# A change to a kernel

A Trainium2 kernel in raw Bass. Each change is traced through the code before it is run; then its result is given, and at the end why.

## The inputs

From the reference program:

~~~python
D_MODEL = 1024
BATCH = 1
SEQ = 512
DEPTH = 2
N_A = DEPTH // 2
N_B = DEPTH - N_A
HEAD_DIM = 64
MEM_LEN = 256
N_MEM_HEADS = 4
MEM_WIDTH = N_MEM_HEADS * HEAD_DIM
MIX_WIDTH = D_MODEL - MEM_WIDTH
CONV_CH = MIX_WIDTH
CONV_WIDTH = 31
N_FOX_HEADS = MIX_WIDTH // HEAD_DIM
D_FF = 2816
FFN_CONV_WIDTH = 3
BLOCK_Q = 128
RMS_EPS = 1e-6
LN_EPS = 1e-5
ROPE_THETA = 10000.0
N_SB_HEADS = D_MODEL // (2 * HEAD_DIM)
N_DSA_HEADS = D_MODEL // (2 * HEAD_DIM)
N_IDX_HEADS = 4
IDX_DIM = 64
DSA_TOPK_MAX = 256
N_DIFF_HEADS = D_MODEL // (2 * HEAD_DIM)
DIFF_DIM = HEAD_DIM
D_FF_2 = ((-(-8 * D_MODEL // 3)) + 255) // 256 * 256
SB_W = N_SB_HEADS * HEAD_DIM
DSA_W = N_DSA_HEADS * HEAD_DIM
EVEN_SPLITS = (SB_W, SB_W, SB_W, DSA_W, HEAD_DIM, HEAD_DIM, N_IDX_HEADS * IDX_DIM, IDX_DIM, N_IDX_HEADS)
EVEN_IN = sum(EVEN_SPLITS)
EVEN_OUT = SB_W + DSA_W
DIFF_W = N_DIFF_HEADS * 2 * DIFF_DIM
N_EVEN = (DEPTH + 1) // 2
N_ODD = DEPTH // 2
ALPHA = (2 * DEPTH) ** 0.25
def setup_inputs(seed=0):
    out = dict(first_inputs(seed))
    for name, value in second_inputs(seed + 1).items():
        if name != "x":
            out[name + "_2"] = value
    return out
def setup_inputs(seed=0):
    import zlib
    import numpy as np
    out = dict(_drawn_inputs(seed))
    spreads = {}
    factors = {'b_glu': 3.468,
     'ln_b': 3.742,
     'g_kv': 2.741,
     'g_mem': 8.0,
     'b_mod_2': 4.014,
     'lam_q1_2': 6.522,
     'lam_k1_2': 5.073,
     'lam_q2_2': 4.9,
     'lam_k2_2': 8.0,
     'subln_g_2': 22.841,
     'b_dw_f': 3.641}
    for name, (base, spread) in spreads.items():
        noise = np.random.default_rng([zlib.crc32(name.encode()), seed]).standard_normal(out[name].shape)
        drawn = base * np.exp(spread * noise) if base else spread * noise
        out[name] = jnp.asarray(drawn.astype(out[name].dtype))
    for name, factor in factors.items():
        out[name] = (out[name] * factor).astype(out[name].dtype)
    return out
~~~

## The kernel

This version passes the check below. Parts that the changes do not touch are left out, as marked.

~~~python
import itertools
import math
from contextlib import ExitStack
import concourse.bass as bass
from concourse import mybir
F32 = mybir.dt.float32
F32R = mybir.dt.float32r
B16 = mybir.dt.bfloat16
I32 = mybir.dt.int32
ACT = mybir.ActivationFunctionType
ALU = mybir.AluOpType
AX = mybir.AxisListType
P = 128
D = 1024
KD = D // P
SEQ = 512
QT = SEQ // P
MEM = 256
DH = 64
# ... lines 20 to 31 left out
LN_EPS = 1e-5
# ... lines 33 to 43 left out
MOD_STRIP = 1024
MOD_PARTS = 12
GROUP = 32
# ... lines 47 to 50 left out
def build(nc, a, out):
    ctx = ExitStack()
    with ctx:
        def sb(name, shape, dt=F32, where=ctx):
            return where.enter_context(nc.sbuf_tensor(name, shape, dt))
        xT = sb("xT", [P, KD, SEQ])
# ... lines 57 to 59 left out
        ident = sb("ident", [P, P])
        ident16 = sb("ident16", [P, P], B16)
        ones = sb("ones", [P, P])
        mean_of = sb("mean_of", [P, P])
        causal = sb("causal", [P, P])
        causal16 = sb("causal16", [P, P], B16)
        before = sb("before", [P, P])
# ... lines 67 to 73 left out
        acc = sb("acc", [P, SEQ])
        accq = sb("accq", [P, SEQ])
        rstd = sb("rstd", [P, SEQ])
        tmpA = sb("tmpA", [P, 4, SEQ])
# ... lines 78 to 89 left out
        rstd_col = small[:, 12:16]
# ... lines 91 to 95 left out
        mod_plus = sb("mod_plus", [P, 96])
# ... lines 97 to 113 left out
        row_of, rows = {}, 0
        for name, v in vectors:
            row_of[name] = rows
            rows += v.shape[0]
        VT = -(-rows // P)
        cols = sb("cols", [P, VT * P])
        with ExitStack() as side:
# ... lines 121 to 126 stand in the diff
            keep = sb("keep", [P, 2, 1280], F32, side)
            stick_w = sb("stick_w", [P, 2, 1280], F32, side)
            suffix = sb("suffix", [P, 2, 3 * P], F32, side)
        sb("side", [P, 2 * KD * SEQ])
        with ExitStack() as main:
            tok_n012 = sb("tok_n012", [P, 3, D], F32, main)
            tok_mem0 = sb("tok_mem0", [P, D], F32, main)
            tok_n3 = sb("tok_n3", [P, D], F32, main)
            sb("tokens_end", [P, 2, D], F32, main)
# ... lines 136 to 160 left out
            gate = sb("gate", [P, SEQ], F32, main)
# ... lines 162 to 172 left out
        with ExitStack() as main:
            difQ = sb("difQ", [P, 8, SEQ], F32, main)
            difK = sb("difK", [P, 8, SEQ], F32, main)
            difV = sb("difV", [P, QT, D], F32, main)
# ... lines 177 to 182 stand in the diff
        def col(name, k):
            k = k + row_of[name]
            return cols[:, k:k + 1] if isinstance(k, int) else cols[:, bass.ds(k, 1)]
        def one_col(t, k):
            return t[:, k:k + 1] if isinstance(k, int) else t[:, bass.ds(k, 1)]
        def at(t, k, lo=0, hi=SEQ):
            return t[:, k, lo:hi] if isinstance(k, int) else t[:, bass.ds(k, 1), lo:hi].rearrange("p a n -> p (a n)")
        def span(t, lo, n):
            return t[:, :, lo:lo + n] if isinstance(lo, int) else t[:, :, bass.ds(lo, n)]
        class Signal:
            made = []
            def __init__(self, name, engine):
                self.sem = ctx.enter_context(nc.semaphore(name))
                self.count = START
                self.engine = engine
                Signal.made.append(self)
            def reserve(self, n):
                first = self.count
                self.count += n
                return first
        def sem(name):
            return ctx.enter_context(nc.semaphore(name))
        tensor_done, scalar_done, vector_done = sem("tensor_done"), sem("scalar_done"), sem("vector_done")
        eps_in = sem("eps_in")
        constants_in, vectors_in, first_vectors_in, tables_in = sem("constants_in"), sem("vectors_in"), sem("first_vectors_in"), sem("tables_in")
        x_in, mem_in = [sem("x_in%d" % t) for t in range(QT)], [sem("mem_in%d" % t) for t in range(2)]
        vectors_turned, columns_taken = sem("vectors_turned"), sem("columns_taken")
# ... lines 210 to 216 stand in the diff
        rows_landed = [sem("rows_landed0"), sem("rows_landed1")]
        gate_stored = sem("gate_stored")
        gate_kept = nc.dram_tensor("gate_kept", (FOX, SEQ), F32).ap()
        scaled, normed, gate_ready = Signal("scaled", "dve"), Signal("normed", "dve"), Signal("gate_ready", "dve")
        heads_taken, rows_in = Signal("heads_taken", "act"), Signal("rows_in", "pe")
        summed, sums_in, turned_heads = Signal("summed", "pe"), Signal("sums_in", "pe"), Signal("turned_heads", "pe")
        logits_in, turned_in, value_in = Signal("logits_in", "pe"), Signal("turned_in", "pe"), Signal("value_in", "pe")
        stick_z, stick_sum, stick_pv = Signal("stick_z", "pe"), Signal("stick_sum", "pe"), Signal("stick_pv", "pe")
        index_in, spread_out = Signal("index_in", "pe"), Signal("spread_out", "pe")
        plains, means = Signal("plains", "act"), Signal("means", "act")
# ... lines 227 to 232 left out
        squares, roots, highs = Signal("squares", "act"), Signal("roots", "act"), Signal("highs", "act")
        swapped, gates = Signal("swapped", "act"), Signal("gates", "act")
        ff_pre, ff_silu, ff_high = Signal("ff_pre", "act"), Signal("ff_silu", "act"), Signal("ff_high", "act")
        staged, exp_in, turned_act = Signal("staged", "act"), Signal("exp_in", "act"), Signal("turned_act", "act")
        stick_keep, stick_wt, relus = Signal("stick_keep", "act"), Signal("stick_wt", "act"), Signal("relus", "act")
        sparse_values, sparse_keys = Signal("sparse_values", "act"), Signal("sparse_keys", "act")
        values_read, values_turned = Signal("values_read", "act"), Signal("values_turned", "pe")
        sums_added, acc_ready, inverted = Signal("sums_added", "dve"), Signal("acc_ready", "dve"), Signal("inverted", "dve")
        rotated, glu_done, ff_scaled = Signal("rotated", "dve"), Signal("glu_done", "dve"), Signal("ff_scaled", "dve")
# ... lines 242 to 247 stand in the diff
                if s.engine == name:
                    eng.sem_inc(s.sem, START)
        class NoErrands:
            def tensor(self, pe, st):
                pass
            def scalar(self, act, st):
                pass
            def vector(self, dve, st):
                pass
# ... lines 257 to 259 left out
        class Strip:
# ... lines 261 to 271 left out
            def load(self, sp):
                to = raw[:, self.slot, 0:self.size].rearrange("p (k c) -> p k c", k=self.kt)
                sp.wait_ge(weights_low.sem, START + self.n - 1)
                for lo, hi, src in self.pieces:
                    sp.dma_start(to[:, :, lo:hi], src).then_inc(raw_landed[self.slot], 16)
# ... lines 277 to 298 left out
        def split_high(act, n):
# ... lines 300 to 302 left out
            act.wait_ge(raw_landed[st.slot], st.all_landed)
            if n >= SLOTS:
                act.wait_ge(tile_done.sem, Strip.made[n - SLOTS].tiles[-1].done)
# ... lines 306 to 326 left out
        class Run:
# ... lines 328 to 350 left out
            def multiply_gated(self, pe, pair, srcH, srcL, gate):
# ... lines 352 to 355 left out
                def high(tile, k):
                    dst, operands = into[tile]
                    pe.matmul(dst, *operands(wH, srcH, k), start=(k == order[0]), stop=False)
# ... lines 359 to 413 left out
        def columns(w, lo, n, k0=0, kt=KD):
            return span(w.rearrange("(k p) c -> p k c", p=P)[:, k0:k0 + kt, :], lo, n)
        def plain(w, lo=0, k0=0, kt=KD):
# ... lines 417 to 419 left out
        class Gate:
            def __init__(self, signal_high, signal_low, tiles, first=0):
                self.signal_high, self.signal_low, self.first, self.tiles = signal_high, signal_low, first, tiles
                self.high0, self.low0 = signal_high.reserve(tiles), signal_low.reserve(tiles)
            def high(self, pe, k):
                if 0 <= k - self.first < self.tiles:
                    pe.wait_ge(self.signal_high.sem, self.high0 + k - self.first + 1)
# ... lines 427 to 429 left out
        class Take:
            lag = 1
            def attach(self, run):
                self.run = run
# ... lines 434 to 447 left out
            def scalar_take(self, act, s, st):
                for tile in st.tiles:
                    self.scalar_tile(act, tile)
            def vector_take(self, dve, s, st):
                for tile in st.tiles:
                    self.vector_tile(dve, tile)
# ... lines 454 to 459 left out
        class TakeCopy(Take):
            def __init__(self, dst, scale=1.0):
                self.dst, self.scale = dst, scale
            def scalar_take(self, act, s, st):
                tile = st.tiles[0]
                act.wait_ge(tile_done.sem, tile.done)
                act.activation(self.dst[:, 2 * s, :], ps[:, tile.bank, :], ACT.Copy, scale=self.scale).then_inc(bank_read[tile.bank].sem, 1)
            def vector_take(self, dve, s, st):
                tile = st.tiles[1]
                dve.wait_ge(tile_done.sem, tile.done)
                dve.tensor_scalar(self.dst[:, 2 * s + 1, :], ps[:, tile.bank, :], self.scale, None, ALU.mult).then_inc(bank_read[tile.bank].sem, 1)
        class TakeByScalar(Take):
            def __init__(self, dst, n=SEQ, first=0, scale=1.0):
                self.dst, self.n, self.first, self.scale = dst, n, first, scale
# ... lines 474 to 478 left out
            def __init__(self, dst, scale=lambda s: 1.0):
                self.dst, self.scale = dst, scale
# ... lines 481 to 485 left out
            def __init__(self, dst):
                self.dst = dst
# ... lines 488 to 502 left out
            def __init__(self, dst, root):
                self.dst, self.root = dst, root
# ... lines 505 to 514 left out
            def __init__(self, layer):
                self.layer = layer
            def scalar_take(self, act, s, st):
                tile = st.tiles[0]
                act.wait_ge(tile_done.sem, tile.done)
                act.activation(memV[:, 2 * self.layer:2 * self.layer + 2, :], ps[:, tile.bank, 0:2 * MEM].rearrange("p (t c) -> p t c", t=2),
                               ACT.Copy).then_inc(bank_read[tile.bank].sem, 1)
        class TakeRope(Take):
            lag = 2
            def __init__(self, dst, scale=lambda f: 1.0):
                self.dst, self.scale = dst, scale
            def attach(self, run):
                self.run = run
                tiles = sum(len(st.tiles) for st in run.strips)
                self.swap0, self.turned0 = swapped.reserve(tiles), rotated.reserve(tiles)
# ... lines 530 to 550 left out
        class TakeSparse(TakeRope):
            ROPED = {(0, 0): 0, (1, 0): 1, (1, 1): 2}
            def attach(self, run):
                self.run = run
                self.swap0, self.turned0 = swapped.reserve(3), rotated.reserve(3)
                self.read0, self.keys0 = values_read.reserve(1), sparse_keys.reserve(1)
# ... lines 557 to 576 left out
        class TakeResidual(Take):
            def __init__(self, gain=None, then=None, norm=None, aside=None, step0=0):
                self.gain, self.then, self.norm, self.aside, self.step0 = gain, then, norm, aside, step0
            def attach(self, run):
# ... lines 581 to 587 left out
            def scalar_take(self, act, s, st):
# ... lines 589 to 594 left out
                for tile in st.tiles:
                    k, x = 2 * s + tile.f, xT[:, 2 * s + tile.f, :]
                    act.wait_ge(bank_read[tile.bank].sem, tile.read)
                    act.wait_ge(sums_added.sem, self.added0 + s - 1)
                    act.activation(tmpA[:, tile.slot, :], x, ACT.Square).then_inc(squares.sem, 1)
# ... lines 600 to 602 left out
            def vector_take(self, dve, s, st):
                for tile in st.tiles:
                    t, x = ps[:, tile.bank, :], xT[:, 2 * s + tile.f, :]
                    dve.wait_ge(tile_done.sem, tile.done)
                    if self.gain is None:
                        dve.tensor_tensor(x, t, x, ALU.add).then_inc(bank_read[tile.bank].sem, 1)
                    else:
                        g = self.gain + 2 * s + tile.f
                        dve.scalar_tensor_tensor(x, t, mod_plus[:, g:g + 1], x, ALU.mult, ALU.add).then_inc(bank_read[tile.bank].sem, 1)
# ... lines 612 to 615 left out
                first, second = st.tiles
                if self.then == "sums":
# ... lines 618 to 624 left out
                    if s == self.folded - 1:
                        dve.drain().then_inc(acc_ready.sem, 1)
                if s == 0:
                    dve.wait_ge(squares.sem, self.square0 + 2)
                    last = dve.tensor_tensor(accq[:, :], tmpA[:, first.slot, :], tmpA[:, second.slot, :], ALU.add)
                else:
                    dve.wait_ge(squares.sem, self.square0 + 2 * s + 1)
                    dve.tensor_tensor(accq[:, :], accq[:, :], tmpA[:, first.slot, :], ALU.add)
                    dve.drain()
                    dve.wait_ge(squares.sem, self.square0 + 2 * s + 2)
                    last = dve.tensor_tensor(accq[:, :], accq[:, :], tmpA[:, second.slot, :], ALU.add)
                last.then_inc(sums_added.sem, 1)
                if self.then == "split":
                    for tile in st.tiles:
                        k = 2 * s + tile.f
                        x, mine = xT[:, k, :], hH[:, k, :].bitcast(F32)
                        dve.wait_ge(highs.sem, self.gate.high0 + k + 1)
                        if self.norm is None:
                            dve.tensor_tensor(hL[:, k, :], x, mine, ALU.subtract).then_inc(lows.sem, 1)
# ... lines 644 to 649 stand in the diff
                self.gate0, self.glu0 = gates.reserve(len(run.strips)), glu_done.reserve(len(run.strips))
            def scalar_take(self, act, s, st):
                value, gate_in = st.tiles
                act.wait_ge(tile_done.sem, gate_in.done)
                act.wait_ge(glu_done.sem, self.glu0 + s - 1)
                act.activation(tmpA[:, s % 2, :], ps[:, gate_in.bank, :], ACT.Sigmoid, bias=col("b_glu", s + NCONV)
                               ).then_inc(gates.sem, 1)
            def vector_take(self, dve, s, st):
                value, gate_in = st.tiles
                dve.wait_ge(gates.sem, self.gate0 + s + 1)
                dve.sem_inc(bank_read[gate_in.bank].sem, 1)
                dve.scalar_tensor_tensor(conv_v[:, s, :], ps[:, value.bank, :], col("b_glu", s),
                                         tmpA[:, s % 2, :], ALU.add, ALU.mult).then_inc(bank_read[value.bank].sem, 1)
                dve.drain().then_inc(glu_done.sem, 1)
        class TakeForget(Take):
            def attach(self, run):
                self.run = run
                self.logged0, self.ready0 = gates.reserve(1), gate_ready.reserve(1)
            def scalar_tile(self, act, tile):
                act.wait_ge(bank_read[tile.bank].sem, tile.read)
# ... lines 670 to 675 left out
                act.activation(tmpA[0:FOX, 1, :], tmpA[0:FOX, 0, :], ACT.Ln, bias=1.0).then_inc(gates.sem, 1)
            def vector_tile(self, dve, tile):
                dve.wait_ge(tile_done.sem, tile.done)
                dve.tensor_tensor(gate[0:FOX, :], ps[0:FOX, tile.bank, :], rstd[0:FOX, :], ALU.mult
                                  ).then_inc(bank_read[tile.bank].sem, 1)
# ... lines 681 to 687 left out
        class TakeFF(Take):
            def __init__(self, first, conv=None):
                self.first, self.conv = first, conv
            def attach(self, run):
# ... lines 692 to 698 left out
            def weight(self, tap, s, f):
# ... lines 700 to 780 left out
            def __init__(self, first=0, tiles=KD):
                self.first, self.tiles = first, tiles
                self.gate = Gate(highs, lows, tiles, first)
            def tensor(self, pe):
                pass
            def scalar(self, act):
                pass
            def vector(self, dve):
                pass
        def whole(k, n=SEQ):
            return (tmpA if k < 4 else tmpB)[:, k % 4, 0:n]
        def sum_quarters(pe, bank, weight, src, start, stop):
            for g in range(QT):
                last = pe.matmul(ps[GROUP * g:GROUP * g + GROUP, bank, 0:P], weight[:, 0:GROUP], src[:, g * P:g * P + P], start=start, stop=stop)
            return last
        def spread_quarters(pe, bank, src, row=0):
# ... lines 797 to 800 left out
        quarter_mean, quarter_square = rstd[:, 0:P], rstd[:, P:2 * P]
        quarter_std, quarter_inv, quarter_var = rstd[:, 2 * P:3 * P], rstd[:, 3 * P:4 * P], accq[:, 0:P]
# ... lines 803 to 806 left out
        def fetch_root(act):
            act.activation(spare, eps_ln, ACT.Sqrt)
        class LateRoot(Parts):
            def __init__(self, take, columns=False):
                self.take, self.gate, self.columns = take, take.gate, columns
                self.summed0, self.root0 = summed.reserve(2 if columns else 1), roots.reserve(2 if columns else 1)
                self.inverted0 = inverted.reserve(1)
# ... lines 814 to 834 left out
        class NormParts(Parts):
# ... lines 836 to 846 left out
            def tensor(self, pe):
# ... lines 848 to 853 left out
                if self.bname:
                    for tile in last:
                        pe.wait_ge(bank_read[tile.bank].sem, tile.read)
                        done = sum_quarters(pe, 6, mean_of, xT[:, KD - 2 + tile.f, :], False, tile.f == 1)
                    done.then_inc(summed.sem, 1)
                for tile in last:
                    pe.wait_ge(squares.sem, self.take.square0 + KD - 1 + tile.f)
                    done = sum_quarters(pe, 7, mean_of, tmpA[:, tile.slot, :], False, tile.f == 1)
# ... lines 862 to 939 left out
            def __init__(self):
                stages.append(self)
            def tensor(self, pe):
                pass
            def scalar(self, act):
                pass
            def vector(self, dve):
                pass
# ... lines 948 to 954 left out
            def tensor(self, pe):
                self.prepare.tensor(pe)
                for n, run in enumerate(self.runs):
                    run.multiply(pe, self.sourceH, self.sourceL, self.prepare.gate if n == 0 else None)
            def scalar(self, act):
                self.prepare.scalar(act)
                for run in self.runs:
                    run.take.scalar(act)
            def vector(self, dve):
                self.prepare.vector(dve)
                for run in self.runs:
                    run.take.vector(dve)
# ... lines 967 to 1008 left out
            def __init__(self, pairs):
                self.order = [p.out for p in pairs]
                self.high0, self.low0 = highs.reserve(len(pairs)), lows.reserve(len(pairs))
            def high(self, pe, k):
                if k in self.order:
                    pe.wait_ge(highs.sem, self.high0 + self.order.index(k) + 1)
# ... lines 1015 to 1018 left out
            def __init__(self, *gates):
                self.gates, self.gate = gates, self
            def high(self, pe, k):
                for g in self.gates:
                    g.high(pe, k)
# ... lines 1024 to 1224 left out
            def __init__(self, norm, pairs):
                super().__init__(pairs)
                self.norm = norm
# ... lines 1228 to 1281 left out
            def high(self, act, n):
                act.wait_ge(normed.sem, self.normed0 + n + 1)
                act.activation(gH[:, n, :], difK[:, n, :], ACT.Copy).then_inc(highs.sem, 1)
# ... lines 1285 to 1330 left out
            def __init__(self, forget, mixed, first):
                self.forget, self.mixed, self.first = forget, mixed, first
# ... lines 1333 to 1343 left out
            def __init__(self, tiles, arrived, first):
                self.tiles, self.arrived, self.first = tiles, arrived, first
                self.root0, self.normed0 = roots.reserve(len(tiles)), normed.reserve(len(tiles))
# ... lines 1347 to 1361 left out
            def __init__(self, tokens):
                self.tokens = tokens
                self.turned0 = turned_heads.reserve(KD)
                self.high0, self.low0 = highs.reserve(KD), lows.reserve(KD)
# ... lines 1366 to 1389 left out
            def __init__(self):
                self.turned0, self.taken0 = turned_heads.reserve(KD), heads_taken.reserve(KD)
                self.turned = self.turned0 + KD
# ... lines 1393 to 1399 left out
            def take(self, act, k):
                act.wait_ge(turned_heads.sem, self.turned0 + k + 1)
                act.activation(xT[:, k, :], ps[:, 6 + k % 2, :], ACT.Copy).then_inc(heads_taken.sem, 1)
        class MemTurn:
            def __init__(self, tokens, raw_turn):
                self.tokens, self.raw_turn = tokens, raw_turn
                self.turned0 = turned_heads.reserve(KD // 2)
                self.high0, self.low0 = highs.reserve(KD // 2), lows.reserve(KD // 2)
# ... lines 1408 to 1434 left out
            def __init__(self):
                self.summed0 = mod_summed.reserve(MOD_PARTS)
                self.formed0, self.turned0 = mod_formed.reserve(4 * MOD_PARTS), mod_turned.reserve(MOD_PARTS)
                self.rows0, self.taken0 = mod_rowed.reserve(MOD_PARTS), mod_taken.reserve(MOD_PARTS)
# ... lines 1439 to 1489 left out
            def __init__(self, modulation, first, parts):
                self.modulation, self.first, self.parts = modulation, first, parts
                self.adds, self.forms, self.turns, self.settles, self.biases = {}, {}, {}, {}, set()
# ... lines 1493 to 1670 left out
        class ConvGate(Parts):
            def __init__(self, norm, pairs):
                self.norm, self.pairs, self.gate = norm, pairs, self
            def high(self, pe, k):
# ... lines 1675 to 1682 left out
            def scalar(self, act):
                self.norm.scalar(act)
            def vector(self, dve):
                self.norm.vector(dve)
        class Opening(Stage):
# ... lines 1688 to 1703 left out
            def side(self, pe):
# ... lines 1705 to 1707 left out
            def tensor(self, pe):
# ... lines 1709 to 1712 left out
                side = self.side(pe)
# ... lines 1714 to 1821 left out
        class Angles:
            def __init__(self):
                self.ready0, self.made0 = angles_in.reserve(1), tables_made.reserve(1)
# ... lines 1825 to 1842 left out
            def vector_step(self, dve, n):
# ... lines 1844 to 1862 left out
                if n == 6:
                    dve.wait_ge(tables_made.sem, self.made0 + 1)
# ... lines 1865 to 1868 left out
            def scalar_step(self, act, n):
                if n == 5:
                    act.wait_ge(angles_in.sem, self.ready0 + 1)
# ... lines 1872 to 1874 left out
        class Choose:
            ROUNDS = TOPK // 8
            def __init__(self, sparse, strips):
                self.sparse, self.units = sparse, [(h, qt) for h in range(IDX) for qt in range(1, QT)]
                n = len(self.units)
                self.index0, self.relu0, self.used0 = index_in.reserve(n), relus.reserve(n), scored.reserve(n)
# ... lines 1881 to 1887 stand in the diff
                if i == 2:
                    pe.wait_ge(values_read.sem, self.sparse.read0 + 1)
                    for t in range(QT):
                        last = pe.transpose(ps[:, 7, t * P:t * P + P], angle[:, 0, t * P:t * P + P], ident[:, :])
# ... lines 1892 to 1895 left out
                for n in self.scored_in.get(i, ()):
# ... lines 1897 to 1900 left out
                    lo, seen = h % 2 * DH, (qt + 1) * P
# ... lines 1902 to 1919 left out
            def vector(self, dve, st):
# ... lines 1921 to 1924 left out
                for n in self.scored_in.get(i, ()):
# ... lines 1926 to 1928 left out
                    weight, to = spV[:, qt, DH + h:DH + h + 1], chosen[:, qt, 0:seen]
                    if h == 0:
                        dve.tensor_scalar(to, angle[:, n % 4, 0:seen], weight, None, ALU.mult).then_inc(scored.sem, 1)
                    else:
                        dve.scalar_tensor_tensor(to, angle[:, n % 4, 0:seen], weight, to, ALU.mult, ALU.add).then_inc(scored.sem, 1)
# ... lines 1934 to 1958 left out
        class Stick(Stage):
# ... lines 1960 to 1978 left out
            def logits(self, pe, i):
# ... lines 1980 to 1982 left out
                for k, f in self.FIRST.items():
# ... lines 1984 to 1989 left out
                    for h in range(2):
                        lo = h * DH
# ... lines 1992 to 1997 left out
            def sums(self, pe, i, h):
# ... lines 1999 to 2012 left out
            def values(self, pe, i):
# ... lines 2014 to 2019 left out
                for k in range(QT):
# ... lines 2021 to 2023 left out
                    for h in range(2):
                        lo = i * P + h * DH
# ... lines 2026 to 2036 left out
            def take_high(self, act, i):
                act.wait_ge(stick_pv.sem, self.pv0 + i + 1)
                act.activation(gH[:, i, :], ps[:, self.bank(i), :], ACT.Copy).then_inc(highs.sem, 1)
            def scalar(self, act):
                fetch_table(act, ACT.Softplus)
                for i in range(self.PAIRS):
# ... lines 2043 to 2048 left out
                    for h in range(2):
                        for part, (lo, hi) in enumerate(((0, SEQ), (SEQ, 1280))):
                            act.wait_ge(stick_sum.sem, self.sum0 + 4 * i + 2 * h + part + 1)
                            act.activation(stick_w[:, h, lo:hi], self.z(h)[:, lo:hi], ACT.Exp).then_inc(stick_wt.sem, 1)
# ... lines 2053 to 2064 left out
            def take_low(self, dve, i):
                dve.wait_ge(highs.sem, self.gate.high0 + i + 1)
                dve.tensor_tensor(gL[:, i, :], ps[:, self.bank(i), :], gH[:, i, :].bitcast(F32), ALU.subtract).then_inc(lows.sem, 1)
            def vector(self, dve):
# ... lines 2069 to 2073 left out
                    self.choose.rounds(dve, 2)
                self.choose.rounds(dve, Choose.ROUNDS)
                self.choose.finish(dve)
# ... lines 2077 to 2110 stand in the diff
                    if n % 2:
                        sp.wait_ge(turned_act.sem, self.act0 + n // 2 + 1)
                    else:
                        sp.wait_ge(turned_dve.sem, self.dve0 + n // 2 + 1)
                    sp.dma_start(out[0][t * P:t * P + P, h * 512:h * 512 + 512], tok_out[:, t, h * 512:h * 512 + 512]).then_inc(out_written, 16)
                sp.wait_ge(out_written, 16 * KD)
# ... lines 2117 to 2134 left out
        opening.norm = ConvNorm(opening.conv)
# ... lines 2136 to 2138 left out
        def conv_ff(l, residual, last, aside=None):
            FeedForward(LateRoot(residual), lambda t: pairs_of(a["w_up"][l], t * P, a["w_up"][l], FF + t * P), a["w_down"][l], last, conv=l,
                        aside=aside, errands=ModulationShare(modulation, l * MOD_PARTS // 2, MOD_PARTS // 2))
        residual = TakeResidual(then="split", norm=("g_ffn", 0))
# ... lines 2143 to 2145 left out
        last = TakeResidual(then="split")
# ... lines 2147 to 2152 left out
        ahead = Run("A", 2, KD, lambda s: strip_of(w_b, CONV) if s == 0 else strip_of(w, 0),
                    TakeScaled(lambda s, f: (q_mem1 if s == 0 else foxK)[:, f, :], lambda s: SCALE if s == 0 else 1.0),
                    gain=lambda s: of_kv if s else of_q)
# ... lines 2156 to 2161 left out
        rest = Run("A", 5, KD, lambda s: strip_of(w_b if order[s][0] == "q" else w, order[s][1] * STRIP),
                   TakeScaled(lambda s, f: (foxQ if order[s][0] == "q" else foxK)[:, 2 * order[s][1] + f, :],
                              lambda s: SCALE if order[s][0] == "q" else 1.0),
                   gain=lambda s: of_q if order[s][0] == "q" else of_kv)
# ... lines 2166 to 2179 left out
        mixed = Mixed([mem_pair(q_mem1[:, p, :], 1, p, 6 + p, made(ahead, 0, p)) for p in range(2)] + [fox_pair(p) for p in range(6)],
                      (3, 5), (rest,), pace=22, values_ready=fox_values_ready)
        rows, fox_mixed = GateRows(forget.take, mixed, 2), mixed
        use_banks(*range(RING))
        residual = TakeResidual(then="split", norm=("g_ffn", KD))
        Products(Gates(mixed.gate), Run("A", 4, KD, plain(a["w_out"][1]), residual), source=heads)
        last = TakeResidual(then="squares")
        conv_ff(1, residual, last)
        def modulate(l, chunk):
            return 48 * l + KD * chunk
# ... lines 2190 to 2206 left out
        for run in even_runs:
# ... lines 2208 to 2215 left out
        mixed = Mixed([sparse_pair(p) for p in range(4)], (1, 3, 5), values_ready=sparse_values_ready)
        mixed.before.append((stick_wt, stick.wt0 + 4 * stick.PAIRS))
        residual, last = TakeResidual(modulate(0, 2), "sums"), TakeResidual(modulate(0, 5), "sums")
# ... lines 2219 to 2242 left out
        def dif_values_ready(pe):
            for st in dif_values.strips:
                for tile in st.tiles:
# ... lines 2246 to 2255 stand in the diff
            while n:
                m = min(n, P - r0 % P)
                k = r0 - row_of[name]
# ... lines 2259 to 2262 left out
        def _(sp):
            for t in range(QT):
                sp.dma_start(tok_x[:, t, :], a["x"][0][t * P:t * P + P, :]).then_inc(x_in[t], 16)
            for to, src in first_vector_loads:
                sp.dma_start(to, src).then_inc(first_vectors_in, 16)
# ... lines 2268 to 2275 left out
        def _(pool):
# ... lines 2277 to 2298 left out
            for to, src in vector_loads:
                pool.dma_start(to, src).then_inc(vectors_in, 16)
            pool.dma_start(rope_const, a["rope_const"]).then_inc(tables_in, 16)
            pool.dma_start(gate_bias[0:FOX, :], a["b_f"].rearrange("(h o) -> h o", o=1)).then_inc(tables_in, 16)
            pool.dma_start(cosT[:, :].bitcast(I32), a["positions_2"][0].partition_broadcast(P)).then_inc(tables_in, 16)
            for n, name in enumerate(("lam_q1_2", "lam_k1_2", "lam_q2_2", "lam_k2_2")):
                pool.dma_start(lams[:, n, :], a[name][0].partition_broadcast(P)).then_inc(tables_in, 16)
            pool.wait_ge(turned_heads.sem, opening.raw_turn.turned)
            modulation.load(pool, 0, MOD_PARTS // 2)
            rows.load(pool)
# ... lines 2309 to 2314 stand in the diff
            barriers = 0
            for n, stage in enumerate(stages):
                if n and stage.apart:
# ... lines 2318 to 2362 left out
~~~

## The check

Each version is built for the chip and then run in the instruction-level simulator with its race detector on. The run must end, and the outputs must be finite and agree with the reference within bounds. A version can fail by a data race, a semaphore race, a deadlock, NaN or inf, wrong values, a read of memory that it has not written, or a refusal by the build. The simulator fills memory that was never written with NaN and refuses most reads of bytes that still belong to an earlier tile.

## Change 1, to the kernel above

~~~diff
--- before.py
+++ after.py
@@ -121,6 +121,8 @@
             hH = sb("hH", [P, KD, SEQ], F32R, side)
             hL = sb("hL", [P, KD, SEQ], F32R, side)
         with ExitStack() as side:
+            yT = sb("yT", [P, KD, SEQ], F32, side)
+        with ExitStack() as side:
             qS = sb("qS", [P, 2, SEQ], F32, side)
             kS = sb("kS", [P, 2, SEQ], F32, side)
         with ExitStack() as side:
@@ -177,6 +179,14 @@
             pick_mean = sb("pick_mean", [P, 8, 32], F32, main)
         with ExitStack() as main:
             tok_out = sb("tok_out", [P, QT, D], F32, main)
+            sb("out_end", [P, KD, SEQ], F32, main)
+            affine_rows = sb("affine_rows", [P, D], F32, main)
+            affine_high = sb("affine_high", [P, D], F32R, main)
+            affine = sb("affine", [P, D], F32R, main)
+            moment_high = sb("moment_high", [P, P], F32R, main)
+            moments = sb("moments", [P, P], F32R, main)
+            row_sets = sb("row_sets", [P, GROUP], F32, main)
+            row_marks = sb("row_marks", [P, 4], F32, main)
         ps = ctx.enter_context(nc.psum_tensor("ps", [P, 8, SEQ], F32))
         angle = probsT[:, :, :, :].rearrange("p a b n -> p (a b) n")
         ff_tmp = tmpB[:, 2:4, :]
@@ -210,7 +220,7 @@
         raw_landed = [sem("raw_landed0"), sem("raw_landed1")]
         mod_landed = [sem("mod_landed%d" % u) for u in range(MOD_SLOTS)]
         mod_free = [sem("mod_free%d" % u) for u in range(MOD_SLOTS)]
-        out_written = sem("out_written")
+        out_written, affine_in = sem("out_written"), sem("affine_in")
         weights_high, weights_low = Signal("weights_high", "act"), Signal("weights_low", "dve")
         bank_read = [Signal("bank_read%d" % b, "pool") for b in range(RING)]
         tile_done = Signal("tile_done", "pe")
@@ -242,6 +252,9 @@
         parts, lows = Signal("parts", "dve"), Signal("lows", "dve")
         ff_conv, ff_prod, ff_low = Signal("ff_conv", "dve"), Signal("ff_prod", "dve"), Signal("ff_low", "dve")
         max_in, turned_dve, head_out = Signal("max_in", "dve"), Signal("turned_dve", "dve"), Signal("head_out", "dve")
+        weighted, affine_split = Signal("weighted", "act"), Signal("affine_split", "act")
+        weighted_last, variance_in, moments_in = Signal("weighted_last", "dve"), Signal("variance_in", "dve"), Signal("moments_in", "dve")
+        affine_made, std_turned = Signal("affine_made", "dve"), Signal("std_turned", "pe")
         stick_suffix, scored = Signal("stick_suffix", "dve"), Signal("scored", "dve")
         def start_signals(eng, name):
             for s in Signal.made:
@@ -644,6 +657,77 @@
                         else:
                             dve.scalar_tensor_tensor(hL[:, k, :], x, col(self.norm[0], self.norm[1] + k), mine, ALU.mult, ALU.subtract
                                                      ).then_inc(lows.sem, 1)
+        class TakeLast(TakeResidual):
+            def __init__(self, gain, weight):
+                super().__init__(gain)
+                self.weight = weight
+            def attach(self, run):
+                self.run = run
+                self.square0, self.added0 = squares.reserve(KD), sums_added.reserve(KD // 2)
+                self.weighted0, self.last0, self.ready0 = weighted.reserve(KD - 1), weighted_last.reserve(1), acc_ready.reserve(1)
+                self.split0, self.made0 = affine_split.reserve(1), affine_made.reserve(1)
+            def scalar_take(self, act, s, st):
+                if s == 1:
+                    act.wait_ge(affine_in, 16 * 2 * QT)
+                    act.activation(affine_high[:, :], affine_rows[:, :], ACT.Copy).then_inc(affine_split.sem, 1)
+                if s == KD // 2 - 1:
+                    fetch_root(act)
+                for tile in st.tiles:
+                    k, x = 2 * s + tile.f, xT[:, 2 * s + tile.f, :]
+                    act.wait_ge(bank_read[tile.bank].sem, tile.read)
+                    act.wait_ge(sums_added.sem, self.added0 + s - 1)
+                    act.activation(tmpA[:, tile.slot, :], x, ACT.Square).then_inc(squares.sem, 1)
+                    if k < KD - 1:
+                        act.activation(yT[:, k, :], x, ACT.Copy, scale=col(self.weight[0], self.weight[1] + k)).then_inc(weighted.sem, 1)
+            def take(self, dve, s, tile):
+                k = 2 * s + tile.f
+                dve.wait_ge(tile_done.sem, tile.done)
+                dve.scalar_tensor_tensor(xT[:, k, :], ps[:, tile.bank, :], mod_plus[:, self.gain + k:self.gain + k + 1], xT[:, k, :],
+                                         ALU.mult, ALU.add).then_inc(bank_read[tile.bank].sem, 1)
+                dve.drain()
+            def vector_take(self, dve, s, st):
+                first, second = st.tiles
+                if s == 0:
+                    self.mark_rows(dve)
+                self.take(dve, s, first)
+                if s == KD // 2 - 1:
+                    dve.tensor_tensor(acc[:, :], acc[:, :], xT[:, KD - 2, :], ALU.add)
+                    dve.drain().then_inc(acc_ready.sem, 1)
+                    dve.wait_ge(squares.sem, self.square0 + KD - 1)
+                    dve.tensor_tensor(accq[:, :], accq[:, :], tmpA[:, first.slot, :], ALU.add)
+                    dve.drain().then_inc(sums_added.sem, 1)
+                    self.take(dve, s, second)
+                    dve.tensor_scalar(yT[:, KD - 1, :], xT[:, KD - 1, :], col(self.weight[0], self.weight[1] + KD - 1), None, ALU.mult
+                                      ).then_inc(weighted_last.sem, 1)
+                    return
+                self.take(dve, s, second)
+                if s == 0:
+                    dve.tensor_tensor(acc[:, :], xT[:, 0, :], xT[:, 1, :], ALU.add)
+                    dve.wait_ge(squares.sem, self.square0 + 2)
+                    dve.tensor_tensor(accq[:, :], tmpA[:, first.slot, :], tmpA[:, second.slot, :], ALU.add)
+                else:
+                    dve.tensor_tensor(acc[:, :], acc[:, :], xT[:, 2 * s, :], ALU.add)
+                    dve.drain()
+                    dve.tensor_tensor(acc[:, :], acc[:, :], xT[:, 2 * s + 1, :], ALU.add)
+                    dve.wait_ge(squares.sem, self.square0 + 2 * s + 2)
+                    dve.tensor_tensor(accq[:, :], accq[:, :], tmpA[:, first.slot, :], ALU.add)
+                    dve.drain()
+                    dve.tensor_tensor(accq[:, :], accq[:, :], tmpA[:, second.slot, :], ALU.add)
+                dve.drain().then_inc(sums_added.sem, 1)
+                if s == 1:
+                    dve.wait_ge(affine_split.sem, self.split0 + 1)
+                    dve.scalar_tensor_tensor(affine[:, :], affine_high[:, :].bitcast(F32), row_marks[:, 3:4], affine_rows[:, :],
+                                             ALU.mult, ALU.add).then_inc(affine_made.sem, 1)
+            def mark_rows(self, dve):
+                dve.tensor_reduce(row_sets[:, :], ident[:, :].rearrange("p (g q) -> p q g", g=QT), AX.X, ALU.add)
+                dve.drain()
+                dve.tensor_reduce(row_marks[:, 0:1], row_sets[:, 0:3], AX.X, ALU.add, negate=True)
+                dve.tensor_reduce(row_marks[:, 1:2], row_sets[:, 3:6], AX.X, ALU.add)
+                dve.tensor_reduce(row_marks[:, 2:3], row_sets[:, 2:4], AX.X, ALU.add, negate=True)
+                dve.tensor_tensor(row_marks[:, 3:4], row_sets[:, 0:1], row_sets[:, 5:6], ALU.add)
+                dve.drain()
+                dve.tensor_scalar(row_marks[:, 3:4], row_marks[:, 3:4], -1.0, None, ALU.mult)
+                dve.drain()
         class TakeGlu(Take):
             def attach(self, run):
                 self.run = run
@@ -1881,7 +1965,7 @@
                 self.turn0, self.values0 = values_turned.reserve(1), sparse_values.reserve(1)
                 self.order = {st.n: i for i, st in enumerate(strips)}
                 self.scored_in = {2: range(0, n // 2), 3: range(n // 2, n)}
-                self.rounds_in = {4: 1, 5: 1, 6: 2, 7: 2, 8: 2, 9: 2}
+                self.rounds_in = {4: 1, 5: 1, 6: 2, 7: 2, 8: 2, 9: 1}
                 self.rounds_left = self.ROUNDS - sum(self.rounds_in.values())
             def tensor(self, pe, st):
                 i = self.order[st.n]
@@ -2077,34 +2161,105 @@
                 self.take_low(dve, self.PAIRS - 1)
         class Output(Stage):
             apart = False
-            def __init__(self, norm):
+            STATS = 7
+            def __init__(self, take):
                 super().__init__()
-                self.norm = norm
+                self.take = take
                 self.turn0, self.act0, self.dve0 = turned_heads.reserve(KD), turned_act.reserve(QT), turned_dve.reserve(QT)
+                self.summed0, self.square0, self.mean0 = summed.reserve(2), squares.reserve(1), means.reserve(1)
+                self.variance0, self.root0, self.moment0 = variance_in.reserve(1), roots.reserve(1), moments_in.reserve(1)
+                self.std0, self.inverse0 = std_turned.reserve(1), inverted.reserve(1)
+                tiles = [t for st in take.run.strips for t in st.tiles]
+                self.last_tile = tiles[-1]
+                self.blocks = [(6, None)] + [(t.bank, t) for t in tiles[2:]] + [(self.STATS, None)]
+            def load(self, pool, mixed):
+                pool.wait_ge(value_in.sem, mixed.value0 + len(mixed.units))
+                pool.memset(affine_rows[:, :], 0.0)
+                pool.drain()
+                for t in range(QT):
+                    for lo, name in ((GROUP * t, "ln_ffn_g_2"), (GROUP * t + 3, "ln_ffn_b_2")):
+                        pool.dma_start(affine_rows[lo:lo + 3, :], a[name][1].partition_broadcast(3)).then_inc(affine_in, 16)
+            def add_quarters(self, pe, lo, src, start, stop):
+                for g in range(QT):
+                    last = pe.matmul(ps[GROUP * g:GROUP * g + GROUP, self.STATS, lo:lo + P], mean_of[:, 0:GROUP], src[:, g * P:g * P + P],
+                                     start=start, stop=stop, skip_group_check=True)
+                return last
+            def turn(self, pe, n):
+                h, t = n // QT, n % QT
+                bank, tile = self.blocks[n]
+                if tile is not None:
+                    pe.wait_ge(bank_read[bank].sem, tile.read)
+                for k in range(4):
+                    pe.matmul(ps[:, bank, k * P:k * P + P], yT[:, 4 * h + k, t * P:t * P + P], ident[:, :], start=(k == 0), stop=True,
+                              is_transpose=True, skip_group_check=True)
+            def correct(self, pe, n):
+                h, t = n // QT, n % QT
+                rows = slice(GROUP * t, GROUP * t + GROUP)
+                pe.matmul(ps[:, self.blocks[n][0], :], moments[rows, :], affine[rows, h * 512:h * 512 + 512], start=False, stop=True,
+                          skip_group_check=True).then_inc(turned_heads.sem, 1)
             def tensor(self, pe):
-                self.norm.tensor(pe)
-                for n in range(KD):
-                    h, t = n // QT, n % QT
-                    if n >= 4:
-                        pe.wait_ge(turned_act.sem, self.act0 + (n - 3) // 2)
-                        pe.wait_ge(turned_dve.sem, self.dve0 + (n - 2) // 2)
-                    for k in range(4):
-                        if t == 0:
-                            self.norm.gate.high(pe, 4 * h + k)
-                        last = pe.transpose(ps[:, n % 4, k * P:k * P + P], xT[:, 4 * h + k, t * P:t * P + P], ident[:, :])
-                    last.then_inc(turned_heads.sem, 1)
+                take = self.take
+                pe.wait_ge(acc_ready.sem, take.ready0 + 1)
+                self.add_quarters(pe, 0, acc, True, False)
+                pe.wait_ge(sums_added.sem, take.added0 + KD // 2)
+                self.add_quarters(pe, P, accq, False, False)
+                pe.wait_ge(bank_read[self.last_tile.bank].sem, self.last_tile.read)
+                self.add_quarters(pe, 0, xT[:, KD - 1, :], False, True).then_inc(summed.sem, 1)
+                pe.wait_ge(weighted.sem, take.weighted0 + 4)
+                self.turn(pe, 0)
+                pe.wait_ge(squares.sem, take.square0 + KD)
+                self.add_quarters(pe, P, tmpA[:, self.last_tile.slot, :], False, True).then_inc(summed.sem, 1)
+                for n in range(1, 4):
+                    self.turn(pe, n)
+                pe.wait_ge(roots.sem, self.root0 + 1)
+                pe.transpose(ps[:, self.STATS, 2 * P:3 * P], quarter_std, ident[:, :]).then_inc(std_turned.sem, 1)
+                pe.wait_ge(affine_made.sem, take.made0 + 1)
+                pe.wait_ge(moments_in.sem, self.moment0 + 1)
+                for n in range(4):
+                    self.correct(pe, n)
+                pe.wait_ge(weighted.sem, take.weighted0 + KD - 1)
+                pe.wait_ge(weighted_last.sem, take.last0 + 1)
+                for n in range(4, KD):
+                    if n == KD - 1:
+                        pe.wait_ge(inverted.sem, self.inverse0 + 1)
+                    self.turn(pe, n)
+                    self.correct(pe, n)
             def scalar(self, act):
-                self.norm.scalar(act)
+                act.wait_ge(summed.sem, self.summed0 + 1)
+                act.activation(quarter_square, ps[:, self.STATS, 0:P], ACT.Square).then_inc(squares.sem, 1)
+                act.activation(quarter_mean, ps[:, self.STATS, 0:P], ACT.Copy, scale=row_marks[:, 0:1]).then_inc(means.sem, 1)
+                act.wait_ge(variance_in.sem, self.variance0 + 1)
+                act.activation(quarter_std, quarter_var, ACT.Sqrt).then_inc(roots.sem, 1)
+                act.wait_ge(inverted.sem, self.inverse0 + 1)
                 for n in range(1, KD, 2):
                     h, t = n // QT, n % QT
                     act.wait_ge(turned_heads.sem, self.turn0 + n + 1)
-                    act.activation(tok_out[:, t, h * 512:h * 512 + 512], ps[:, n % 4, :], ACT.Copy).then_inc(turned_act.sem, 1)
+                    act.activation(tok_out[:, t, h * 512:h * 512 + 512], ps[:, self.blocks[n][0], :], ACT.Copy, scale=rstd_col[:, t:t + 1]
+                                   ).then_inc(turned_act.sem, 1)
             def vector(self, dve):
-                self.norm.vector(dve)
+                mixed = accq[:, P:2 * P]
+                dve.wait_ge(squares.sem, self.square0 + 1)
+                dve.wait_ge(summed.sem, self.summed0 + 2)
+                dve.tensor_tensor(quarter_var, ps[:, self.STATS, P:2 * P], quarter_square, ALU.subtract)
+                dve.drain()
+                dve.tensor_scalar(quarter_var, quarter_var, 0.0, LN_EPS, ALU.max, ALU.add).then_inc(variance_in.sem, 1)
+                dve.wait_ge(means.sem, self.mean0 + 1)
+                dve.wait_ge(roots.sem, self.root0 + 1)
+                dve.scalar_tensor_tensor(mixed, quarter_std, row_marks[:, 1:2], quarter_mean, ALU.mult, ALU.add)
+                dve.drain()
+                dve.tensor_copy(moment_high[:, :], mixed)
+                dve.drain()
+                dve.scalar_tensor_tensor(moments[:, :], moment_high[:, :].bitcast(F32), row_marks[:, 2:3], mixed, ALU.mult, ALU.add
+                                         ).then_inc(moments_in.sem, 1)
+                dve.wait_ge(std_turned.sem, self.std0 + 1)
+                stds = ps[:, self.STATS, 2 * P:3 * P].rearrange("p (t q) -> p t q", t=QT)[:, :, 0]
+                dve.reciprocal(rstd_col, stds)
+                dve.drain().then_inc(inverted.sem, 1)
                 for n in range(0, KD, 2):
                     h, t = n // QT, n % QT
                     dve.wait_ge(turned_heads.sem, self.turn0 + n + 1)
-                    dve.tensor_copy(tok_out[:, t, h * 512:h * 512 + 512], ps[:, n % 4, :]).then_inc(turned_dve.sem, 1)
+                    dve.tensor_scalar(tok_out[:, t, h * 512:h * 512 + 512], ps[:, self.blocks[n][0], :], rstd_col[:, t:t + 1], None, ALU.mult
+                                      ).then_inc(turned_dve.sem, 1)
             def store(self, sp):
                 for n in range(KD):
                     h, t = n // QT, n % QT
@@ -2246,10 +2401,11 @@
                     dif_values.take.ready(pe, tile)
         mixed = Mixed([dif_pair(p) for p in range(8)], (3, 5), (rest,), pace=24, values_ready=dif_values_ready, norm=HeadNorm())
         use_banks(*range(RING))
-        residual, last = TakeResidual(modulate(1, 2), "sums"), TakeResidual(modulate(1, 5), "sums")
+        dif_mixed = mixed
+        residual, last = TakeResidual(modulate(1, 2), "sums"), TakeLast(modulate(1, 5), ("ln_ffn_g", KD))
         Products(Gates(mixed.gate), Run("A", 4, KD, plain(a["w_out_odd_2"][0]), residual), source=heads)
         gated_ff(1, residual, last)
-        output = Output(NormParts(last, "ln_ffn_g", KD, "ln_ffn_b"))
+        output = Output(last)
         vector_loads, first_vector_loads = [], []
         for name, v in vectors:
             r0, n = row_of[name], v.shape[0]
@@ -2309,6 +2465,7 @@
             pool.wait_ge(value_in.sem, fox_mixed.value0 + len(fox_mixed.units))
             pool.wait_ge(max_in.sem, fox_mixed.max0 + 2 * len(fox_mixed.units))
             modulation.load(pool, MOD_PARTS // 2, MOD_PARTS // 2)
+            output.load(pool, dif_mixed)
         @block.tensor
         def _(pe):
             start_signals(pe, "pe")
~~~

### Trace

**Step 1. The hunks in order.**
- `yT` [P,8,512] F32 (16 KiB) is laid over `hH`.
- After `tok_out`, the last `main` stack gains `out_end` (16 KiB), `affine_rows`, `affine_high`, `affine` (4 KiB each), `moment_high`, `moments` (512 B each), `row_sets` and `row_marks`.
- Semaphore `affine_in` is new, with signals `weighted`, `affine_split`, `weighted_last`, `variance_in`, `moments_in`, `affine_made`, `std_turned`.
- `TakeLast` replaces the last residual take. It writes `xT`, `yT`, `acc`, `accq`, `tmpA`, the row marks and the split affine rows.
- `rounds_in[9]` goes from 2 to 1.
- `Output` is rewritten. Statistics share bank 7, scaled transposes go to banks 6, ring and 7, and a rank-6 correction follows.
- Wiring: `dif_mixed`, `TakeLast`, `Output(last)`, and `output.load` on pool.

**Step 2. Space.** The last `main` stack sums to 16384 + 16384 + 3·4096 + 2·512 + 128 + 16 = 46224 bytes. Its neighbour `difQ`, `difK`, `difV` already takes 49152, so nothing grows. `affine_rows` starts at byte 32768 of the stack, where `difV` starts. Pool waits for `value_in` at `mixed.value0 + len(mixed.units)`, the last value product, before its memset. Feed-forward buffers are in left-out lines.

**Step 3. Does `yT` overwrite a live `hH`?** ACT writes `yT[:, k]` after `bank_read[tile.bank]`, which follows `tile_done` of a down-projection tile. PE matmuls complete in order, so the up-projection reads precede it. The down-projection source lies in left-out lines.

**Step 4. Affine loads.** Eight DMAs add 16 each, giving 128. ACT waits for `16 * 2 * QT` = 128, the full count. `affine_in` is not a `Signal`, so no START offset is missing. Rows 32t..32t+2 hold g, rows 32t+3..32t+5 hold b, and the rest are zero from the memset, drained before the DMAs. DVE reads them after `affine_split`, which is behind ACT's wait.

**Step 5. Marks and algebra.** `row_sets[p,q]` is 1 where p % 32 = q. Mark 0 is -1 on rows 0..2, mark 1 is +1 on rows 3..5, mark 2 is -1 on rows 2 and 3, and mark 3 becomes -1 on rows 0 and 5.
Row 0 pairs high(-mean) with low(g), row 1 high with high, and row 2 low(-mean) with high(g). Row 3 pairs low(std) with high(b), row 4 high with high, and row 5 high(std) with low(b). The bank then holds g·x - mean·g + std·b, and `rstd_col` divides by std. This is the normalisation.
Drains stand between each dependent pair of mark writes. ACT reads mark 0 far behind later `bank_read` increments.

**Step 6. TakeLast counts.**
- s=0: DVE takes both tiles, waits for squares +2 and raises `sums_added` to +1.
- s=1: ACT needs `added0 + 0`. DVE waits for squares +4 and for `affine_split`, which ACT issues at the head of s=1, so there is no cycle.
- s=3: DVE takes tile 6, signals `acc_ready`, waits for squares +7 and raises `sums_added` to +4. It then takes tile 7 and raises `weighted_last`.
PE waits for +4 = `KD // 2`. `weighted` reaches 7 from k = 0..6. `tmpA` slots are reused two strips later, covered by `added0 + s - 1`.

**Step 7. Written bits.** The first `add_quarters` in bank 7 has start=True in each of four quadrants. Columns P:2P then start with clear bits and overwrite, and later calls add. In `turn`, k=0 clears the bank, k=1..3 land on clear bits, and an fp32 transpose sets its bits. `correct` with start=False therefore adds. The four early corrections use row tiles 0, 32, 64 and 96, but each goes to its own bank. The later ones go each to its own bank too, so no two distinct 32-row tiles meet in a bank.

**Step 8. Block banks.** Assuming a ring of six, tiles 2..7 occupy 4,5,0,1,2,3. With 6 and 7 these are eight distinct banks, none reused. The final block waits for `inverted` before reusing bank 7, after DVE has read and drained `stds`.

**Step 9. Who shares bank 7 while statistics form?** PE ends the mean with `self.add_quarters(pe, 0, xT[:, KD - 1, :], False, True).then_inc(summed.sem, 1)`. That frees ACT, which waits for `summed0 + 1` and reads `ps[:, self.STATS, 0:P]` twice, as Square and as Copy.
PE goes on with `turn(0)`, waits for `take.square0 + KD`, and writes `self.add_quarters(pe, P, tmpA...)` into the same bank 7 in all four quadrants.
Could that wait cover ACT's reads? `take.square0 + 8` is met by ACT's square of tile 7, which ACT issues before its bank 7 reads. ACT's own increment, `self.square0 + 1`, would be the ninth, and PE does not wait for it. `weighted0 + 4` is older still. Only the duration of `turn(0)` separates them.
The columns differ, 0:128 against 128:256, so no byte is contested. The Trainium skill's PSUM page says a TensorE write and a ScalarE read in one bank and quadrant collide even at disjoint columns.
The removed form put the mean in bank 6 and the squares in bank 7, so this overlap is new.

**Step 10. A second pair.** DVE reads `ps[:, self.STATS, P:2 * P]` after `square0 + 1` and `summed0 + 2`. ACT's Copy from bank 7 comes after its Square and is only reported by `means`, for which DVE waits later. Two engines can therefore read bank 7 at once. The same page counts reads against reads as collisions.

**Step 11. The rest of bank 7.** The `quarter_std` transpose waits for `roots`, behind both ACT reads and the drained DVE read. DVE reads `stds` after `std_turned`, and no PE write reaches bank 7 until `inverted`. These are ordered.

**Step 12. Remaining data.** `quarter_var` and `mixed` overwrite `accq` after `summed0 + 2`, behind PE's reads of it. `moments` is ordered by `moments_in`, and `rstd_col` by `inverted` and the drain. The chooser takes its rest with `self.choose.rounds(dve, 2)` in the pair loop, so one round only moves later.

**Step 13. Weighing.** Counts, algebra and byte-level ordering close. The unordered bank 7 sharing in steps 9 and 10 is left, with the PE write against ACT's mean reads met first. It fails if the detector judges PSUM by bank; if it judges by bytes, the version would pass. No certain fault of another kind was found. The forecast is a narrow one for a bank conflict.

Verdict before the run: it fails with a data race (chance of passing: 49 in 100).

### Result

The version failed with a data race.

~~~text
PsumBankConflict: PSUM bank conflict (core 0): PE WRITE(ps) and the earlier Activation READ(ps) both use PSUM bank 7, partitions 0-31, and nothing orders them: the earlier instruction is Activation instruction #1383 and engine PE is only synchronized with Activation instructions through #1381.
Prior Instruction I-17164 : ACT Activation out=[dt.float32@rstd_set:[[512, 128], [1, 128]]] in=[dt.float32@ps_set+3584:[[4096, 128], [1, 128]], 0, dt.float32@row_marks_set:[[4, 128], [1, 1]], 0] func=ActivationFunctionType.Copy  update:S[means]++1
Current Instruction I-14205 :  PE Matmult wait:S[squares]>=98 out=[dt.float32@ps_set+3712:[[4096, 32], [1, 128]]] in=[dt.float32@tmpA_set:[[2048, 128], [1, 128]], dt.float32@mean_of_set:[[128, 128], [1, 32]]] start_tensor_calc=False stop_tensor_calc=True tile_size=(128, 32) tile_position=(0, 0) 
~~~

## Trying a fix

Step 9 found it: ACT #1383, the Copy reporting `means`, reads bank 7, while the PE matmul into `ps_set+3712` has only `squares` >= 98, reaching #1381. PE must wait for `means` before that write; `summed0 + 2` then also orders step 10's DVE read.

~~~diff
--- before.py
+++ after.py
@@ -2209,4 +2209,5 @@
                 self.turn(pe, 0)
                 pe.wait_ge(squares.sem, take.square0 + KD)
+                pe.wait_ge(means.sem, self.mean0 + 1)
                 self.add_quarters(pe, P, tmpA[:, self.last_tile.slot, :], False, True).then_inc(summed.sem, 1)
                 for n in range(1, 4):
~~~

`means` follows both ACT reads of bank 7, so the last square sums start after them, and DVE's read follows through `summed0 + 2`. No cycle arises: ACT needs only `summed0 + 1`, which PE raises before the new wait. No count or space changes. The remaining risk is a fault further down the rewritten output, in the row-tiled corrections, the written bits of bank 7 or the values, which this stop hid. Chance of passing: 80 in 100.

The patched version passed the check.

The run confirms that with the `means` wait the version passes the check; the patched version was not run on a chip. The patch is a cure: PE's write now comes after both ACT reads, and bank 7 stays shared as the change intended. It gives up the overlap of those reads with the last square sums, and with `turn(1)` to `turn(3)`, which, with the ring of six that step 8 assumes, go to other banks and could stand before the wait. Step 10's pair had no run of its own.

## Why change 1 failed

The deciding rule comes from the message and from the Trainium skill's PSUM page: accesses of two engines to one bank and quadrant need an order, even in different columns. Before change 1 the `NormParts` code summed the mean in bank 6 and the squares in bank 7, so ACT's mean reads and the last square sums did not meet. On a chip, by that page, the failing version is exposed too whenever the accesses overlap: error 1004, and wrong data for a colliding read. How often they would overlap is not run.

The trace in hindsight. The forecast of a narrow failure by a bank conflict was right, and step 9 decided it. Step 13 left open whether the detector judges PSUM by bank or by bytes; the message settles that it goes by bank and partitions. Step 10's second pair, DVE's read against ACT's Copy, was not reported. In the patched version it is ordered through PE, since `summed0 + 2` now follows `means`. Step 8 rested on an assumed ring of six and step 3 on left-out source lines.

To carry over. When a change puts more data into one PSUM bank, check every pair of accesses by two engines to the same quadrant of that bank, two reads included, whatever the columns, and confirm that the later access is ordered behind a count raised by the earlier one or by a later compute instruction or drain of its engine.
